# A change to a kernel

A Trainium2 kernel in raw Bass. Each change is traced through the code before it is run; then its result is given, and at the end why.

## The inputs

From the reference program:

~~~python
D_MODEL = 1024
BATCH = 1
SEQ = 1024
DEPTH = 2
CHUNK = 64
HEAD_DIM = 64
N_MIXERS = 2
SWA_Q_HEADS = 16
SWA_KV_HEADS = 4
SWA_WINDOW = 128
SWA_WIN_CHUNKS = SWA_WINDOW // CHUNK
FOX_HEADS = 16
FOX_QBLOCK = 128
D_FF = -(-8 * D_MODEL // (3 * 256)) * 256
ROPE_THETA = 10000.0
RMS_EPS = 1e-6
NEG_INF = -1e30
N_A_LAYERS = (DEPTH + 1) // 2
N_B_LAYERS = DEPTH // 2
kernel_name = "hybrid_swa_sink_fox_trunk"
_drawn_inputs = setup_inputs
def setup_inputs(seed: int = 0) -> dict:
    key = jax.random.key(seed)
    ks = jax.random.split(key, 16)
    f32 = jnp.float32
    D = D_MODEL
    swa_in_w = (SWA_Q_HEADS + 2 * SWA_KV_HEADS) * HEAD_DIM
    fox_in_w = 3 * FOX_HEADS * HEAD_DIM + FOX_HEADS
    x = jax.random.normal(ks[0], (BATCH, SEQ, D), f32)
    norm_mix = 1.0 + 0.05 * jax.random.normal(ks[1], (DEPTH, D), f32)
    norm_ffn = 1.0 + 0.05 * jax.random.normal(ks[2], (DEPTH, D), f32)
    swa_w_in = jax.random.normal(ks[3], (N_A_LAYERS, D, swa_in_w), f32) * D ** -0.5
    swa_sinks = jax.random.normal(ks[4], (N_A_LAYERS, SWA_Q_HEADS), f32)
    swa_w_out = jax.random.normal(ks[5], (N_A_LAYERS, SWA_Q_HEADS * HEAD_DIM, D), f32) * (SWA_Q_HEADS * HEAD_DIM) ** -0.5
    fox_w_in = jax.random.normal(ks[6], (N_B_LAYERS, D, fox_in_w), f32) * D ** -0.5
    fox_f_bias = (jnp.linspace(1.0, 6.0, FOX_HEADS, dtype=f32)[None, :]
                  + 0.1 * jax.random.normal(ks[7], (N_B_LAYERS, FOX_HEADS), f32))
    fox_w_out = jax.random.normal(ks[8], (N_B_LAYERS, FOX_HEADS * HEAD_DIM, D), f32) * (FOX_HEADS * HEAD_DIM) ** -0.5
    ffn_w_gate_up = jax.random.normal(ks[9], (DEPTH, D, 2 * D_FF), f32) * D ** -0.5
    ffn_w_down = jax.random.normal(ks[10], (DEPTH, D_FF, D), f32) * D_FF ** -0.5
    norm_final = 1.0 + 0.05 * jax.random.normal(ks[11], (D,), f32)
    return {"x": x, "norm_mix": norm_mix, "norm_ffn": norm_ffn,
            "swa_w_in": swa_w_in, "swa_sinks": swa_sinks, "swa_w_out": swa_w_out,
            "fox_w_in": fox_w_in, "fox_f_bias": fox_f_bias, "fox_w_out": fox_w_out,
            "ffn_w_gate_up": ffn_w_gate_up, "ffn_w_down": ffn_w_down,
            "norm_final": norm_final}
def setup_inputs(seed=0):
    import zlib
    import numpy as np
    out = dict(_drawn_inputs(seed))
    spreads = {}
    factors = {'swa_sinks': 8.0}
    for name, (base, spread) in spreads.items():
        noise = np.random.default_rng([zlib.crc32(name.encode()), seed]).standard_normal(out[name].shape)
        drawn = base * np.exp(spread * noise) if base else spread * noise
        out[name] = __import__('jax').numpy.asarray(drawn.astype(out[name].dtype))
    for name, factor in factors.items():
        out[name] = (out[name] * factor).astype(out[name].dtype)
    return out
~~~

## The kernel

This version passes the check below. Parts that the changes do not touch are left out, as marked.

~~~python
import numpy as np
from contextlib import ExitStack
import concourse.bass as bass
from concourse import mybir
FP32 = mybir.dt.float32
F32R = mybir.dt.float32r
BF16 = mybir.dt.bfloat16
ALU = mybir.AluOpType
ACT = mybir.ActivationFunctionType
AX = mybir.AxisListType
P = 128
SEQ = 1024
D = 1024
KD = D // P
TT = SEQ // P
HALF = SEQ // 2
HD = 64
CHUNK = 64
SWA_Q, SWA_KV = 16, 4
GQ = SWA_Q // SWA_KV
FOX_H = 16
D_FF = 2816
FT = D_FF // P
# ... lines 24 to 27 left out
KH = KD // 2
# ... lines 29 to 32 left out
SCALE = HD ** -0.5
BIG = 1e30
def trunk(nc, x, norm_mix, norm_ffn, swa_w_in, swa_sinks, swa_w_out, fox_w_in, fox_f_bias, fox_w_out,
          w_gate_up, w_down, norm_final, rope, masks, out):
    ctx = ExitStack()
    with ctx:
        base = (nc.sbuf_base + 63) // 64 * 64
        def at(name, kib, shape, dt=FP32):
            return nc.alloc_sbuf_tensor_at(name, shape, dt, offset=base + int(kib * 1024))
        x_t = at("x_t", 0, [P, KD, SEQ])
# ... lines 43 to 79 left out
        gate_out = [at(f"gate_out{i}", 4 * i, [P, SEQ]) for i in range(2)]
        hid_out = [at(f"hid_out{i}", 8 + 4 * i, [P, SEQ]) for i in range(2)]
        a_raw = [at(f"a_raw{i}", 32 + 8 * i, [P, 2, KD, P]) for i in range(2)]
        a_sum = [at(f"a_sum{i}", 48 + 2 * i, [P, KH, P]) for i in range(4)]
        a_hi = [at(f"a_hi{i}", 56 + 4 * i, [P, KH, P], F32R) for i in range(7)]
        a_lo = [at(f"a_lo{i}", 58 + 4 * i, [P, KH, P], F32R) for i in range(7)]
        p1_keep = at("p1_keep", 84, [P, HALF])
        p5_keep = at("p5_keep", 86, [P, HALF])
        p57_keep = at("p57_keep", 88, [P, HALF])
        u2_keep = at("u2_keep", 90, [P, HALF])
        diag_ffn = at("diag_ffn", 84, [P, TT, P])
        rstd_ffn = at("rstd_ffn", 88, [P, SEQ])
        B_AT = (188, 172, 156, 140, 108, 132, 92)
        B_LO = (196, 180, 164, 148, 116, 124, 100)
# ... lines 94 to 101 stand in the diff
        SET_AT = (124, 132, 116, 172, 140, 148)
        set_hi = [at(f"set_hi{i}", k, [P, SEQ], F32R) for i, k in enumerate(SET_AT)]
        set_lo = [at(f"set_lo{i}", k + 4, [P, SEQ], F32R) for i, k in enumerate(SET_AT)]
        set_full = [at(f"set_full{i}", k + 4, [P, SEQ]) for i, k in enumerate(SET_AT)]
        d_even = [at(f"d_even{w}", 32 + 4 * w, [P, KD, P]) for w in range(4)]
        d_odd = [[at(f"d_odd{g}{w}", (108, 92)[g] + 4 * w, [P, KD, P]) for w in range(4)] for g in range(DG)]
        d_diff = [at(f"d_diff{i}", 84 + 2 * i, [P, KH, P]) for i in range(2)]
        d_full = [at(f"d_full{i}", B_LO[i], [P, KH, HALF]) for i in range(4)]
        t_out = at("t_out", 16, [P, 4, HALF])
# ... lines 111 to 122 left out
        gains = small("gains", [P, 5, KD])
# ... lines 124 to 150 left out
        def sem(name):
            return ctx.enter_context(nc.semaphore(name))
# ... lines 153 to 156 left out
        evac_done = sem("evac_done")
# ... lines 158 to 172 left out
        nat_done = sem("nat_done")
# ... lines 174 to 177 left out
        rstd_ready = sem("rstd_ready")
# ... lines 179 to 196 left out
        a_low = sem("a_low")
        prod_a = sem("prod_a")
        prod_b = sem("prod_b")
        p1_kept = sem("p1_kept")
        p5_kept = sem("p5_kept")
# ... lines 202 to 207 stand in the diff
        n_done = sem("n_done")
        t_dve = sem("t_dve")
        b_high = sem("b_high")
        b_low = sem("b_low")
# ... lines 212 to 227 left out
        x_stored = sem("x_stored")
# ... lines 229 to 238 left out
        C_END = C_F1 + KD
        def wait(eng, s, value):
            if not (isinstance(value, int) and value <= 0):
                eng.wait_ge(s, value)
# ... lines 243 to 249 stand in the diff
        D_BEFORE = {2: 0, 3: 1, 4: 3, 5: 2, 6: 4}
        D_TO = ((0, 0), (0, 0), (1, 1), (0, 1), (1, 1), (0, 1), (1, 0))
        D_SUM = {2: 0, 3: 1, 4: 2, 5: 3}
        D_SLOT = (0, 1, 2, 3, 0, 1, 2, 3, 0, 1, 2, 3, 0, 2)
        NORM_SEQ = {(0, None): 0, (1, 0): 1, (1, 1): 2, (2, None): 3, (3, 0): 4, (3, 1): 5, (4, None): 6}
# ... lines 255 to 264 left out
        def prod_at(r, i):
            return (prod_a, 2 * r + i + 1) if i < 2 else (prod_b, 5 * r + i - 1)
        def prod_bank(q, i):
            return bank[4 * q + P_BANK[i]]
        def a_block(q, i):
            if i in S_OF:
                return a_sum[S_OF[i]][:, :, :]
            strip, k0 = {0: (0, 0), 1: (0, KH), 6: (1, KH)}[i]
# ... lines 273 to 296 left out
        def half(h):
            return slice(h * HALF, (h + 1) * HALF)
# ... lines 299 to 419 left out
        def _(sp):
# ... lines 421 to 444 left out
            def load_cum(a, u):
                for e in range(2):
                    wait(sp, a.max_done, a.count(u - 1, e, a.steps - 1) + 1)
                    sp.dma_start(fox_cum(u, e)[:, :], cum_scr[bass.ds(2 * u + e, 1), :].to_broadcast([P, SEQ]))\
                        .then_inc(cum_in[e], 16)
            def load_v(a, u, b):
                wait(sp, a.pv_done, a.groups * (u - 1))
                sp.dma_start(fox_v_of(b)[:, :, :], fox_v[bass.ds(u * P, P), :, :]).then_inc(a.v_in[b], 16)
            def swap_halves(c):
                sp.wait_ge(evac_done, 2 * c + 2)
                wait(sp, c_ready, c)
# ... lines 456 to 470 left out
            def load_a(layer, j, q):
                r = FT * layer + j
                wait(sp, a_low, NP * (r - 1))
                sp.dma_start(a_raw[q][:, 0, :, :], strip(gu_view[layer], j)).then_inc(a_loaded[q], 16)
                sp.dma_start(a_raw[q][:, 1, :, :], strip(gu_view[layer], FT + j)).then_inc(a_loaded[q], 16)
            def store_hid(layer, j, q):
                sp.wait_ge(hid_done, 2 * (FT * layer + j + 1))
                sp.dma_start(hid_scr[:, bass.ds(j, 1), :], hid_out[q][:, :].unsqueeze(1)).then_inc(hid_stored[q], 16)
            def store_t(layer, i):
                sp.wait_ge(t_made, 4 * (KH * DG * layer + i + 1))
# ... lines 481 to 498 left out
            def load_down(layer, c0, stored_x):
# ... lines 500 to 508 left out
                def load_block(n):
# ... lines 510 to 514 left out
                    else:
                        from_dram = hid_half[:, 0 if i == 1 else 1, ks, half(1 if i == 5 else 0)]
                    if (m := d_last_use(n)) is None:
                        sp.wait_ge(*prod_at(last, D_SLOT[n]))
# ... lines 519 to 523 left out
                def load_d(m):
                    load_w(c0 + m, m % 2, view[:, KD * DG:FT, m * P:(m + 1) * P], D_REST, dw_raw)
                def load_x(i):
                    sp.dma_start(x_t[:, 2 * i:2 * i + 2, :], x_scr[:, 2 * i:2 * i + 2, :]).then_inc(x_ffn[i], 16)
                sp.wait_ge(a_low, NP * last)
                for w in range(2):
# ... lines 530 to 541 stand in the diff
                for w in range(4):
# ... lines 543 to 548 stand in the diff
                sp.wait_ge(*prod_at(last, 6))
                for w in range(4):
                    load_odd(1, w)
                for n in range(4, DSTEPS):
                    load_block(n)
# ... lines 554 to 573 left out
            def attention_loads(a):
                if a.fox:
                    sp.wait_ge(gate_stored, 16)
                    sp.wait_ge(stored[0], 16 * FOX_H + 16)
                    sp.wait_ge(x_stored, 16 * (2 * KD + 1))
# ... lines 579 to 599 left out
                sp.dma_start(x_t[:, 0:2, :], x_scr[:, 0:2, :]).then_inc(x_back[k], 16)
                for t0, t1 in ((2, 4), (4, 6), (6, KD)):
                    if a.fox and t0 == 2:
                        sp.wait_ge(a.pv_done, a.total)
                    sp.dma_start(x_t[:, t0:t1, :], x_scr[:, t0:t1, :]).then_inc(x_back[k + 1], 16)
# ... lines 605 to 627 left out
            sp.wait_ge(x_stored, 16)
# ... lines 629 to 653 left out
        def _(pool):
# ... lines 655 to 697 left out
            def down_sums(layer):
                base, last = DP * layer, FT * layer + FT - 1
                pool.wait_ge(a_low, NP * (last + 1))
                for g in range(DG):
                    for i in (2, 3, 4, 5):
                        for w in range(4):
                            even, odd = d_even[w], d_odd[g][w]
                            before = base + 28 * g + w
                            if i == 2:
# ... lines 707 to 710 left out
                                dst, in0, in1, op = a_sum[w][:, :, :], k_half(odd, 0), k_half(odd, 1), ALU.add
                            elif i == 3:
                                pool.wait_ge(d_alow, before + 4 * 2 + 1)
                                dst, in0, in1, op = a_sum[w][:, :, :], a_sum[w][:, :, :], k_half(even, 0), ALU.subtract
                            elif i == 4:
# ... lines 716 to 721 left out
                                dst, in0, in1, op = d_diff[w % 2][:, :, :], k_half(even, 0), k_half(odd, 0), ALU.subtract
                            else:
                                pool.wait_ge(d_alow, before + 4 * 3 + 1)
                                dst, in0, in1, op = a_sum[w][:, :, :], k_half(even, 1), a_sum[w][:, :, :], ALU.subtract
# ... lines 726 to 785 left out
        def _(act):
# ... lines 787 to 814 left out
            def value_copy(p, n, into, before=None):
                if before is not None:
                    act.wait_ge(stored[p], before)
                for h in range(2):
                    act.wait_ge(part_t, 2 * n + h + 1)
                    nc.scalar.activation(into[p][:, half(h)], bank[4 + h], ACT.Copy).then_inc(value_high, 1)
# ... lines 821 to 845 left out
            def probs_high(a, u, e, s):
# ... lines 847 to 850 left out
                wait(act, a.pv_done, a.groups * u + g - 1)
# ... lines 852 to 858 left out
                else:
                    nc.scalar.activation(swa_p[par][:, :], tb, ACT.Copy).then_inc(a.p_act, 1)
            def result_high(a, u, e, s):
                g = a.group(s)
                act.wait_ge(a.pv_done, a.groups * u + g + 1)
                if a.fox:
                    apart(act)
                    nc.scalar.activation(o_hi[g // 2][:, bass.ds(u, 1), g % 2 * 2 * P:(g % 2 + 1) * 2 * P],
                                         bank[O_BANK][:, 0:2 * P].unsqueeze(1), ACT.Copy).then_inc(a.oh_done, 1)
                else:
                    nc.scalar.activation(swa_out(o_hi, u, s), swa_result(), ACT.Copy).then_inc(a.oh_done, 1)
# ... lines 870 to 893 left out
            def update_out(c0, g, layer):
                k, r0 = g + 1, FT * layer
                for j in range(2 * KD):
# ... lines 897 to 899 left out
                    act.wait_ge(evac_done, 2 * (c0 + j) + 2)
                    if j == KD + 1:
                        act.wait_ge(nat_done, NORM_SEQ[k, 0])
                    elif j >= 2:
                        act.wait_ge(sq_used, SQ_USED[g] + j - 1 - (1 if j > KD + 1 else 0))
                    nc.scalar.activation(sq_ffn[j % 2][:, :], x_t[:, m, half(h)], ACT.Square).then_inc(sq_done, 1)
                    if h:
                        act.dma_start(x_scr[:, m, :], x_t[:, m, :]).then_inc(x_stored, 16)
                    if 0 <= j - 2 < NP:
                        weight_high(r0, 0, j - 2)
                    if j == KD + 1:
# ... lines 911 to 920 stand in the diff
                        c, m = c0 + 2 * i + p, 2 * i + p
                        for h in range(2):
                            act.wait_ge(evac_done, 2 * c + h + 1)
                            apart(act)
                            dst = (h_hi if c_next else x_fin)[:, bass.ds(m, 1), half(h)]
                            nc.scalar.activation(dst, x_t[:, bass.ds(m, 1), half(h)], ACT.Copy,
                                                 scale=gains[:, k + 1, bass.ds(m, 1)]).then_inc(hi_done, 1)
                            squares(m, k, h)
                        if c_next:
                            act.dma_start(x_scr[:, bass.ds(m, 1), :], x_t[:, bass.ds(m, 1), :]).then_inc(x_stored, 16)
# ... lines 931 to 937 left out
            def weight_high(r, q, i):
                if i in S_OF:
                    act.wait_ge(a_summed, 4 * r + i - 1)
                elif i != 1:
# ... lines 942 to 954 stand in the diff
            def down_weight_high(layer, c):
                g, i, w = d_split(c)
                if c >= NP:
                    act.wait_ge(d_prod, DP * layer + c - NP + 1)
                else:
                    act.wait_ge(*prod_at(FT * layer + FT - 1, c))
# ... lines 961 to 966 left out
                nc.scalar.activation(a_hi[c % NP][:, :, :], d_operand(g, i, w), ACT.Copy).then_inc(d_ahigh, 1)
            def down_block_high(layer, n):
                act.wait_ge(d_block_in[n % 4], d_loads(layer, n))
                nc.scalar.activation(b_hi[D_SLOT[n]][:, :, :], d_full[D_SLOT[n]][:, :, :], ACT.Copy).then_inc(d_bhigh, 1)
            def down_act(layer, c0):
                for c in range(DP):
                    if c % 4 == 2 and c // 4 + 2 < DSTEPS:
                        down_block_high(layer, c // 4 + 2)
                    if c + NP < DP:
                        down_weight_high(layer, c + NP)
                    if c in D_SET_TICK:
                        set_part_high(layer, D_SET_TICK.index(c))
# ... lines 979 to 989 stand in the diff
                act.wait_ge(c_done, 4 * r + 1)
                nc.scalar.activation(gate_out[q][:, half(0)], gate_out[q][:, half(0)], ACT.Silu).then_inc(silu_done, 1)
                act.wait_ge(*prod_at(r, 2))
                wait(act, p57_kept, r)
                nc.scalar.activation(p5_keep[:, :], bk(2), ACT.Copy).then_inc(p5_kept, 1)
                if not last:
                    weight_high(r + 1, 1 - q, 2)
                    weight_high(r + 1, 1 - q, 3)
# ... lines 998 to 1002 left out
                act.wait_ge(*prod_at(r, 4))
                wait(act, c_done, 4 * r)
                nc.scalar.activation(u2_keep[:, :], bk(4), ACT.Copy).then_inc(u2_kept, 1)
                if not last:
                    weight_high(r + 1, 1 - q, 4)
                    weight_high(r + 1, 1 - q, 5)
# ... lines 1009 to 1012 left out
                act.wait_ge(c_done, 4 * r + 3)
                nc.scalar.activation(gate_out[q][:, half(1)], gate_out[q][:, half(1)], ACT.Silu).then_inc(silu_done, 1)
                if not last:
                    weight_high(r + 1, 1 - q, 6)
                else:
                    down_weight_high(layer, 5)
# ... lines 1019 to 1030 stand in the diff
                    for q in range(2):
                        products_act(r0 + 2 * i + q, q)
                products_act(r0 + FT - 2, 0)
                products_act(r0 + FT - 1, 1, False, True, layer, c0)
                down_act(layer, c0)
            act.dma_start(gains[:, 0:1, :], norm_mix[0:1].rearrange("a (k p) -> p a k", p=P), allow_slow_non_contiguous=True).then_inc(gain_in, 16)
            for t in range(TT):
                ps, here = start_ps(t), (slice(None), slice(None), slice(t * P, (t + 1) * P))
                act.wait_ge(xin_t, t + 1)
                nc.scalar.activation(h_hi[here], ps, ACT.Copy)
                nc.scalar.activation(x_t[here], ps, ACT.Copy).then_inc(start_copy, 1)
# ... lines 1042 to 1045 left out
            act.dma_start(x_scr[:, :, :], x_t[:, :, :]).then_inc(x_stored, 16)
# ... lines 1047 to 1056 left out
            act.wait_ge(x_stored, 16)
# ... lines 1058 to 1064 left out
            nc.scalar.activation(wf_hi, wf_raw[:, :, :], ACT.Copy).then_inc(gate_w, 1)
# ... lines 1066 to 1098 left out
            act.wait_ge(x_stored, 16 * (2 * KD + 1))
# ... lines 1100 to 1112 left out
        def _(dve):
# ... lines 1114 to 1138 left out
            def norm_diag(k, part=None):
                norm_factor(k, part)
                diag, c = (diag_ffn if k % 2 else diag_lin), norm_cols(part)
                n = c.stop - c.start
                V.tensor_tensor(diag[:, c, :], ident[:, :].unsqueeze(1).to_broadcast([P, n, P]),
                                nat_y[:, c].unsqueeze(2).to_broadcast([P, n, P]), ALU.mult).then_inc(diag_done, 1)
# ... lines 1145 to 1157 left out
            def scores(a, u, e, s):
# ... lines 1159 to 1162 left out
                if a.fox:
# ... lines 1164 to 1166 left out
                    for i, t in enumerate(a.tiles[s]):
                        here = slice(fox_at(t), fox_at(t) + fox_w(t))
                        last = V.tensor_tensor_reduce(out=score[sl][:, here], in0=ps[:, here],
                                                      in1=fox_cum(u, e)[:, 0:fox_w(t)],
                                                      scale=SCALE, scalar=3.0e38, op0=ALU.add, op1=ALU.min,
# ... lines 1172 to 1184 left out
            def inverse(a, u, e, s):
# ... lines 1186 to 1191 left out
                else:
                    V.tensor_reduce(psum_l[sl][:, 1:4], swa_score[sl][:, P:4 * P].rearrange("p (b w) -> p b w", b=3),
                                    AX.X, ALU.add).then_inc(a.rows_done, 1)
# ... lines 1195 to 1199 left out
            def probs_copy(a, u, e, s):
                g = a.group(s)
                if a.fox and s:
                    wait(dve, a.pv_done, a.groups * u + g - 1)
# ... lines 1204 to 1207 left out
                if not a.fox and s % 2:
                    wait(dve, a.pv_done, a.groups * u + g - 1)
                    dve.wait_ge(a.t_done, a.fill(u, e, s) + 1)
                    V.tensor_copy(swa_p[g % 2][:, :], a.bank_of(e, s, 0)[0]).then_inc(a.p_dve, 1)
            def result_low(a, u, e, s):
                g = a.group(s)
                dve.wait_ge(a.oh_done, a.groups * u + g + 1)
                if a.fox:
                    at0 = (slice(None), bass.ds(u, 1), slice(g % 2 * 2 * P, (g % 2 + 1) * 2 * P))
                    V.tensor_tensor(o_lo[g // 2][at0], bank[O_BANK][:, 0:2 * P].unsqueeze(1), o_hi[g // 2][at0].bitcast(FP32),
                                    ALU.subtract).then_inc(a.o_free, 1)
# ... lines 1219 to 1248 left out
            def add_strip(c, m, p):
                for h in range(2):
                    dve.wait_ge(mm_done, 2 * c + h + 1)
                    xs = x_t[:, bass.ds(m, 1), half(h)]
                    V.tensor_tensor(xs, bank[2 * p + h].unsqueeze(1), xs, ALU.add).then_inc(evac_done, 1)
            def update_out(c0, layer, back, k):
                for j in range(2 * KD):
# ... lines 1256 to 1261 left out
                    V.tensor_tensor(x_t[:, m, half(h)], bank[j % 4], x_t[:, m, half(h)], ALU.add).then_inc(evac_done, 2)
                    if j < 2 * KD - 2:
                        low(c0 + j + 2, j % 2)
                    if 0 <= j - 2 < NP:
# ... lines 1266 to 1280 stand in the diff
                        dve.wait_ge(hi_done, 2 * k + h + 1)
                        V.scalar_tensor_tensor(out=h_lo[:, k, half(h)], in0=x_t[:, k, half(h)],
                                               scalar=gains[:, 2, k:k + 1], in1=h_hi[:, k, half(h)].bitcast(FP32),
                                               op0=ALU.mult, op1=ALU.subtract).then_inc(h_ready, 1)
# ... lines 1285 to 1289 left out
                        low_part(m - 1)
                if c_next:
                    low_part(KD - 1)
            def weight_low(r, q, i):
# ... lines 1294 to 1330 stand in the diff
                    .then_inc(set_low, 1)
            def hidden_mixed(layer, r, i):
                n, (even, odd) = 4 * (KH * DG * layer + i), hid_out
                dve.wait_ge(hid_done, 2 * (r + 1))
                wait(dve, t_stored, 16 * (KH * DG * layer + i))
                V.tensor_tensor(t_out[:, 0, :], even[:, half(1)], even[:, half(0)], ALU.subtract).then_inc(t_made, 1)
                V.tensor_tensor(t_out[:, 1, :], odd[:, half(1)], even[:, half(1)], ALU.subtract).then_inc(t_made, 1)
                dve.wait_ge(t_made, n + 1)
                V.tensor_tensor(t_out[:, 2, :], odd[:, half(1)], t_out[:, 0, :], ALU.subtract).then_inc(t_made, 1)
                dve.wait_ge(t_made, n + 3)
                V.tensor_tensor(t_out[:, 3, :], odd[:, half(0)], t_out[:, 2, :], ALU.subtract).then_inc(t_made, 1)
# ... lines 1342 to 1352 left out
            def down_dve(layer, c0):
                base = DP * layer
                for c in range(DP):
# ... lines 1356 to 1358 left out
                    if c < 4:
                        dve.wait_ge(x_ffn[D_PAIRS[w]], 16 * (layer + 1))
                    dve.wait_ge(d_prod, base + c + 1)
                    wait(dve, d_add, base + c - 3)
                    V.tensor_tensor(x_t[:, m, half(h)], d_bank(c), x_t[:, m, half(h)], ALU.add).then_inc(d_add, 1)
                    if c % 4 == 2 and c // 4 + 2 < DSTEPS:
                        down_block_low(layer, c // 4 + 2)
                    if c + NP < DP:
                        down_weight_low(layer, c + NP)
                    if c in D_SET_TICK:
                        set_part_low(layer, D_SET_TICK.index(c))
                    if c in D_W_TICK:
                        d_low(c0 + D_W_TICK.index(c), D_W_TICK.index(c))
            def products_dve(r, j, q, first=False, last=False, layer=0, c0=0):
# ... lines 1373 to 1388 stand in the diff
                V.tensor_tensor(p57_keep[:, :], bk(3), p5_keep[:, :], ALU.add).then_inc(p57_kept, 1)
                if not last:
                    weight_low(r + 1, 1 - q, 3)
                else:
                    down_weight_low(layer, 0)
                    down_block_low(layer, 0)
                    down_weight_low(layer, 1)
                    down_weight_low(layer, 2)
# ... lines 1397 to 1434 stand in the diff
                with dve.Fori(1, KH * DG) as i:
                    for q in range(2):
                        products_dve(r0 + 2 * i + q, 2 * i + q, q)
                    hidden_mixed(layer, r0 + 2 * i + 1, i)
                with dve.Fori(KH * DG, FT // 2 - 1) as i:
                    for q in range(2):
                        products_dve(r0 + 2 * i + q, 2 * i + q, q)
                products_dve(r0 + FT - 2, FT - 2, 0)
                products_dve(r0 + FT - 1, FT - 1, 1, False, True, layer, c0)
                down_dve(layer, c0)
            V.memset(eps_c[:, :], EPS)
            for t in range(TT):
                here = (slice(None), slice(None), slice(t * P, (t + 1) * P))
                dve.wait_ge(start_copy, t + 1)
                V.tensor_tensor(h_lo[here], start_ps(t), h_hi[here].bitcast(FP32), ALU.subtract).then_inc(h_ready, 1)
                wait(dve, start_sum, t)
                V.tensor_tensor_reduce(out=work_c[:, :], in0=start_x[t][:, :], in1=start_x[t][:, :], scale=1.0, scalar=0.0,
                                       op0=ALU.mult, op1=ALU.add, accum_out=start_ssq[:, t:t + 1]).then_inc(start_sum, 1)
# ... lines 1453 to 1456 left out
            dve.wait_ge(rstd_ready, 2)
            def rope_finish(c):
# ... lines 1459 to 1461 left out
                V.tensor_tensor(work_b[:, :], work_b[:, :], rope_sin[:, :], ALU.mult).then_inc(sin_done, 1)
                dve.wait_ge(sin_done, c + 1)
                dve.wait_ge(cos_done, c + 1)
                if c == 0:
                    dve.wait_ge(x_stored, 16)
                if c < SWA_Q // 2:
                    V.scalar_tensor_tensor(out=swa_q[:, c, :], in0=work_b[:, :], scalar=-1.0, in1=rope_part[:, :],
                                           op0=ALU.mult, op1=ALU.subtract).then_inc(c_ready, 1)
# ... lines 1470 to 1472 left out
            for c in range(SWA_IN - SWA_V):
# ... lines 1474 to 1478 left out
                if c == 2:
# ... lines 1480 to 1483 left out
                    V.tensor_scalar(sinks[:, :], sinks[:, :], -1.0, None, ALU.mult).then_inc(const_ready, 1)
            for p in range(SWA_V):
                c = SWA_IN - SWA_V + p
                wait(dve, value_high, 2 * p)
# ... lines 1488 to 1500 left out
            dve.wait_ge(rstd_ready, 6)
            dve.wait_ge(gate_w, 1)
            V.memset(wf_both[:, :, FOX_H:2 * FOX_H].bitcast(FP32), 0.0).then_inc(gate_w, 1)
            V.tensor_tensor(wf_lo, wf_raw[:, :, :], wf_hi.bitcast(FP32), ALU.subtract).then_inc(gate_w, 1)
            def fox_in_strip(m, p, scale=-1.0):
                wait(dve, part_low, m)
# ... lines 1507 to 1563 left out
        def _(pe):
# ... lines 1565 to 1596 left out
            def norm_bc(k, part=None):
                pe.wait_ge(diag_done, NORM_SEQ[k, part] + 1)
                diag = diag_ffn if k % 2 else diag_lin
                for h in range(2) if part is None else (part,):
                    T.matmul(bank[6 + h], ones[:, :], diag[:, 4 * h:4 * h + 4, :], start=True, stop=True)\
                        .then_inc(bc_done, 1)
# ... lines 1603 to 1646 left out
            def qk(a, u, e, s, b=0):
# ... lines 1648 to 1669 left out
                else:
                    for b in range(4):
                        c = 2 * s + b // 2
                        first = (c - 1) * CHUNK if c % 2 else c * CHUNK
# ... lines 1674 to 1759 left out
            def attention(a):
                pe.wait_ge(const_ready, 4)
                pe.wait_ge(evac_done, 2 * (C_O1 if a.fox else C_O0))
                pe.wait_ge(rstd_ready, 6 if a.fox else 2)
# ... lines 1764 to 1772 left out
            def out_projection(a, c0, k, layer):
# ... lines 1774 to 1778 left out
                for j in range(2, 2 * KD):
                    h, p = j // KD, j % 2
                    pe.wait_ge(w_split, c0 + j + 1)
                    if j >= 4:
                        pe.wait_ge(evac_done, 2 * (c0 + j - 3))
# ... lines 1784 to 1792 left out
            def product(r, q, i, blocks=None):
                pe.wait_ge(a_low, NP * r + i + 1)
                if blocks is not None:
                    pe.wait_ge(b_low, blocks + i + 1)
                if i == 4:
                    pe.wait_ge(p1_kept, r + 1)
# ... lines 1799 to 1803 left out
                for j in range(KH):
                    T.matmul(out_ps, a_hi[i][:, j, :], b_hi[i][:, j, :], start=not more and j == 0, stop=False,
                             skip_group_check=True)
                    T.matmul(out_ps, a_hi[i][:, j, :], b_lo[i][:, j, :], start=False, stop=False,
                             skip_group_check=True)
                    last = T.matmul(out_ps, a_lo[i][:, j, :], b_hi[i][:, j, :], start=False, stop=j == KH - 1,
                                    skip_group_check=True)
                last.then_inc(prod_at(r, i)[0], 1)
            def products(r, q):
                wait(pe, c_done, 4 * (r - 1))
                for i in range(NP):
                    product(r, q, i)
            def ffn(layer, c0, k):
                r0, b0 = FT * layer, NP * layer
                pe.wait_ge(evac_done, 2 * (c0 - 1))
# ... lines 1819 to 1829 stand in the diff
                    for q in range(2):
                        products(r0 + 2 * i + q, q)
                down_products(layer)
                def set_wait(h, k):
# ... lines 1834 to 1838 left out
            def down_products(layer):
                base, last = DP * layer, FT * layer + FT - 1
                for c in range(DP):
# ... lines 1842 to 1850 left out
                    elif w == 0:
                        pe.wait_ge(c_done, 4 * (last + i))
# ... lines 1853 to 1884 left out
            for h in range(2):
                for k in range(KD):
                    dst = bank[4 + h][0:3 * FOX_H, :]
# ... lines 1888 to 1896 left out
            pe.wait_ge(evac_done, 2 * C_END)
# ... lines 1898 to 1936 left out
~~~

## The check

Each version is built for the chip and then run in the instruction-level simulator with its race detector on. The run must end, and the outputs must be finite and agree with the reference within bounds. A version can fail by a data race, a semaphore race, a deadlock, NaN or inf, wrong values, a read of memory that it has not written, or a refusal by the build. The simulator fills memory that was never written with NaN and refuses most reads of bytes that still belong to an earlier tile. The race detector takes semaphore waits and drains, with what follows from them, as order. Queue order serves between TensorE's matmuls and transposes, except in the row-tile case below; on another engine it does not order a compute instruction's write after an earlier compute instruction's read, whatever the distance. It also counts as data races, when nothing orders them, two engines on one PSUM bank and 32-partition quadrant, reads included; two matmuls from different row tiles of one tiling mode into one bank and quadrant; and two Pool instructions in which different Q7 cores both read or both write the same 16 partitions, the cores being counted from each operand's start partition. A wait on an engine's compute instruction covers its earlier compute instructions. Most reads of SBUF or PSUM bytes last written under another tensor's name are refused, padding included.

## Change 1, to the kernel above

~~~diff
--- before.py
+++ after.py
@@ -94,8 +94,9 @@
         b_hi = [at(f"b_hi{i}", B_AT[i], [P, KH, HALF], F32R) for i in range(7)]
         b_lo = [at(f"b_lo{i}", B_LO[i], [P, KH, HALF], F32R) for i in range(7)]
         b_full = [None, None] + [at(f"b_full{i}", 100 if i == 2 else B_LO[i], [P, KH, HALF]) for i in range(2, 7)]
-        n00, n10, n01 = [at(f"n{w}", k0, [P, KH, HALF]) for w, k0 in (("00", 124), ("10", 132), ("01", 92))]
-        n11 = b_full[5]
+        n00 = at("n00", 124, [P, KH, HALF])
+        b_full[4] = at("b_full4", 132, [P, KH, HALF])
+        rstd_gu = at("rstd_gu", 24, [P, SEQ])
         dw_raw = [at(f"dw_raw{i}", 180 + 4 * i, [P, KD, P]) for i in range(2)]
         dw_hi = [at(f"dw_hi{i}", 188 + 4 * i, [P, KD, P], F32R) for i in range(2)]
         dw_lo = [at(f"dw_lo{i}", 196 + 4 * i, [P, KD, P], F32R) for i in range(2)]
@@ -202,6 +203,8 @@
         p57_kept = sem("p57_kept")
         u2_kept = sem("u2_kept")
         c_done = sem("c_done")
+        c_raw = sem("c_raw")
+        rstd_moved = sem("rstd_moved")
         silu_done = sem("silu_done")
         hid_done = sem("hid_done")
         hid_stored = [sem(f"hid_stored{i}") for i in range(2)]
@@ -243,7 +246,7 @@
         NP = 7
         P_BANK = (0, 2, 1, 3, 0, 1, 3)
         S_OF = {2: 0, 3: 1, 4: 2, 5: 3}
-        D_PAIRS = (3, 0, 1, 2)
+        D_PAIRS = (2, 0, 1, 3)
         D_SET_TICK = (33, 35, 37, 45, 51, 52)
         D_W_TICK = (53, 54)
         D_CHAIN = (0, 1, 0, 1, 1, 0, 1)
@@ -530,12 +533,11 @@
                     load_even(0, w)
                 sp.wait_ge(x_stored, stored_x)
                 sp.wait_ge(t_stored, 16 * KH * DG * (layer + 1))
-                load_x(3)
+                load_x(2)
                 store_hid(layer, FT - 2, 0)
                 sp.wait_ge(a_low, NP * (last + 1))
                 for w in range(2, 4):
                     load_even(0, w)
-                load_x(2)
                 for n in range(4):
                     load_block(n)
                 sp.wait_ge(*prod_at(last, 4))
@@ -543,6 +545,7 @@
                     load_odd(0, w)
                 store_hid(layer, FT - 1, 1)
                 load_x(0)
+                load_x(3)
                 for q in range(2):
                     sp.wait_ge(hid_stored[q], 16 * (FT // 2 * (layer + 1)))
                 load_x(1)
@@ -911,10 +914,12 @@
                         norm_root(k, 0)
                     if j == KD + 2:
                         norm_spread(k, 0)
+                    if j == KD + 3:
+                        scaled(n00, k, 0, 0).then_inc(n_done, 1)
                     if j == KD + 4:
-                        block_high(layer, 0)
+                        block_high(layer, k, 0)
                     if j == KD + 5:
-                        block_high(layer, 1)
+                        block_high(layer, k, 1)
             def update_ffn(c0, k, c_next=None):
                 def pair(i, ahead):
                     for p in range(2):
@@ -942,13 +947,25 @@
                     act.wait_ge(a_loaded[q], 16 * (r - q) + 32)
                 wait(act, *prod_at(r - 1, i))
                 nc.scalar.activation(a_hi[i][:, :, :], a_block(q, i), ACT.Copy).then_inc(a_high, 1)
-            def block_high(layer, i):
-                src = (n00, n10, b_full[2], b_full[3], b_full[4], n11, b_full[6])[i]
-                if i < 2 or i == 5:
-                    act.wait_ge(n_done, 4 * layer + (1, 2, 0, 0, 0, 4)[i])
-                if i >= 2:
-                    act.wait_ge(t_dve, 4 * layer + (0, 0, 1, 2, 3, 4, 4)[i])
-                nc.scalar.activation(b_hi[i][:, :, :], src[:, :, :], ACT.Copy).then_inc(b_high, 1)
+            def scaled(dst, k, kh, h):
+                for j in range(KH):
+                    m = KH * kh + j
+                    last = nc.scalar.activation(dst[:, j, :], x_t[:, m, half(h)], ACT.Copy, scale=gains[:, k, m:m + 1])
+                return last
+            def block_high(layer, k, i):
+                if i == 1:
+                    scaled(b_hi[1], k, 1, 0).then_inc(b_high, 1)
+                    return
+                if i == 5:
+                    act.wait_ge(t_dve, 4 * layer + 4)
+                    act.wait_ge(b_low, NP * layer + 5)
+                    scaled(b_hi[5], k, 1, 1).then_inc(b_high, 1)
+                    return
+                if i == 0:
+                    act.wait_ge(n_done, layer + 1)
+                else:
+                    act.wait_ge(t_dve, 4 * layer + {2: 1, 3: 3, 4: 2, 6: 4}[i])
+                nc.scalar.activation(b_hi[i][:, :, :], (b_full[i] if i else n00)[:, :, :], ACT.Copy).then_inc(b_high, 1)
             def set_part_high(layer, k):
                 act.wait_ge(set_in[k], 16 * (layer + 1))
                 nc.scalar.activation(set_hi[k][:, :], set_full[k][:, :], ACT.Copy).then_inc(set_high, 1)
@@ -979,11 +996,14 @@
                     if c in D_W_TICK:
                         act.wait_ge(d_prod, DP * layer + 4 * 13)
                         d_high(c0 + D_W_TICK.index(c), D_W_TICK.index(c))
+            def keep_first(r, q):
+                act.wait_ge(*prod_at(r, 0))
+                wait(act, c_done, 4 * r - 3)
+                nc.scalar.activation(p1_keep[:, :], prod_bank(q, 0), ACT.Copy).then_inc(p1_kept, 1)
             def products_act(r, q, first=False, last=False, layer=0, c0=0):
                 bk = lambda i: prod_bank(q, i)
-                act.wait_ge(*prod_at(r, 0))
-                wait(act, c_done, 4 * r - 3)
-                nc.scalar.activation(p1_keep[:, :], bk(0), ACT.Copy).then_inc(p1_kept, 1)
+                if not first:
+                    keep_first(r, q)
                 if not last and not first:
                     weight_high(r + 1, 1 - q, 0)
                     weight_high(r + 1, 1 - q, 1)
@@ -1019,12 +1039,19 @@
                     down_weight_high(layer, 6)
             def ffn(layer, c0, k):
                 r0 = FT * layer
+                for i in (2, 3, 4):
+                    block_high(layer, k, i)
+                weight_high(r0 + 1, 1, 0)
                 norm_root(k, 1)
-                for i in range(2):
-                    weight_high(r0 + 1, 1, i)
+                weight_high(r0 + 1, 1, 1)
+                keep_first(r0, 0)
+                for i in (5, 6):
+                    block_high(layer, k, i)
                 norm_spread(k, 1)
-                for i in range(2, NP):
-                    block_high(layer, i)
+                act.wait_ge(b_low, NP * layer + 6)
+                act.wait_ge(x_stored, 16 * (2 * KD * layer + KD + 1))
+                act.wait_ge(rstd_ready, 2 * k + 2)
+                nc.scalar.activation(rstd_gu[:, :], rstd_ffn[:, :], ACT.Copy).then_inc(rstd_moved, 1)
                 products_act(r0, 0, True)
                 products_act(r0 + 1, 1)
                 with act.Fori(1, FT // 2 - 1) as i:
@@ -1266,15 +1293,19 @@
                         weight_low(FT * layer, 0, j - 2)
                     if j == KD + 1:
                         norm_diag(k, 0)
-                    if j == KD + 3:
-                        dve.wait_ge(rstd_ready, 2 * k + 1)
-                        normed(layer, k, n00, 0, 0)
-                    if j == KD + 4:
-                        normed(layer, k, n10, 1, 0)
                     if j == KD + 5:
-                        block_low(layer, 0, n00)
+                        block_low(layer, k, 0)
                     if j == KD + 6:
-                        block_low(layer, 1, n10)
+                        block_low(layer, k, 1)
+                    if j == 2 * KD - 2:
+                        dve.wait_ge(evac_done, 2 * (c0 + j) + 2)
+                        first_minus(b_full[2], k, 0, n00, range(KH))
+                        dve.wait_ge(t_dve, 4 * layer + 1)
+                        for i in range(KH - 1):
+                            minus_part(b_full[4], k, 1, 1, b_full[2], i)
+                    if j == 2 * KD - 1:
+                        dve.wait_ge(evac_done, 2 * (c0 + j) + 2)
+                        minus_part(b_full[4], k, 1, 1, b_full[2], KH - 1).then_inc(t_dve, 1)
             def update_ffn(c0, c_next=None):
                 def low_part(k):
                     for h in range(2):
@@ -1294,37 +1325,41 @@
                 dve.wait_ge(a_high, NP * r + i + 1)
                 V.tensor_tensor(a_lo[i][:, :, :], a_block(q, i), a_hi[i][:, :, :].bitcast(FP32), ALU.subtract)\
                     .then_inc(a_low, 1)
-            def block_low(layer, i, src):
+            def minus_part(dst, k, kh, h, other, j):
+                m = KH * kh + j
+                return V.scalar_tensor_tensor(out=dst[:, j, :], in0=x_t[:, m, half(h)], scalar=gains[:, k, m:m + 1],
+                                              in1=other[:, j, :], op0=ALU.mult, op1=ALU.subtract)
+            def first_minus(dst, k, kh, other, js):
+                for j in js:
+                    last = minus_part(dst, k, kh, 1, other, j)
+                last.then_inc(t_dve, 1)
+            def block_low(layer, k, i):
                 dve.wait_ge(b_high, NP * layer + i + 1)
-                V.tensor_tensor(b_lo[i][:, :, :], src[:, :, :], b_hi[i][:, :, :].bitcast(FP32), ALU.subtract)\
-                    .then_inc(b_low, 1)
-            def normed(layer, k, dst, kh, h):
+                high_part = b_hi[i][:, :, :].bitcast(FP32)
+                if i in (1, 5):
+                    for j in range(KH):
+                        last = minus_part(b_lo[i], k, 1, 0 if i == 1 else 1, high_part, j)
+                else:
+                    if i == 4:
+                        dve.wait_ge(nat_done, NORM_SEQ[k, 1])
+                    last = V.tensor_tensor(b_lo[i][:, :, :], (b_full[i] if i else n00)[:, :, :], high_part, ALU.subtract)
+                last.then_inc(b_low, 1)
+            def blocks_dve(layer, k):
+                dve.wait_ge(n_done, layer + 1)
+                dve.wait_ge(t_dve, 4 * layer + 2)
+                V.tensor_tensor(b_full[3][:, :, :], b_full[4][:, :, :], n00[:, :, :], ALU.subtract).then_inc(t_dve, 1)
+                block_low(layer, k, 2)
+                block_low(layer, k, 3)
+                for i in range(2):
+                    weight_low(FT * layer + 1, 1, i)
+                block_low(layer, k, 4)
+                dve.wait_ge(b_low, NP * layer + 3)
                 for j in range(KH):
-                    m = KH * kh + j
-                    last = V.scalar_tensor_tensor(out=dst[:, j, :], in0=x_t[:, m, half(h)],
-                                                  scalar=gains[:, k, m:m + 1], in1=rstd_ffn[:, half(h)],
-                                                  op0=ALU.mult, op1=ALU.mult)
-                last.then_inc(n_done, 1)
-            def blocks_dve(layer, k):
-                n0, t0 = 4 * layer, 4 * layer
-                def mixed(dst, in0, in1):
-                    V.tensor_tensor(dst[:, :, :], in0[:, :, :], in1[:, :, :], ALU.subtract).then_inc(t_dve, 1)
-                dve.wait_ge(rstd_ready, 2 * k + 2)
-                normed(layer, k, n01, 0, 1)
-                dve.wait_ge(n_done, n0 + 3)
-                mixed(b_full[2], n01, n00)
-                dve.wait_ge(t_dve, t0 + 1)
-                normed(layer, k, n11, 1, 1)
-                block_low(layer, 2, b_full[2])
-                dve.wait_ge(n_done, n0 + 4)
-                mixed(b_full[3], n11, n01)
-                mixed(b_full[4], n11, b_full[2])
-                block_low(layer, 3, b_full[3])
-                dve.wait_ge(t_dve, t0 + 3)
-                mixed(b_full[6], n10, b_full[4])
-                block_low(layer, 4, b_full[4])
-                block_low(layer, 5, n11)
-                block_low(layer, 6, b_full[6])
+                    last = minus_part(b_full[6], k, 1, 0, b_full[4], j)
+                last.then_inc(t_dve, 1)
+                norm_diag(k, 1)
+                block_low(layer, k, 5)
+                block_low(layer, k, 6)
             def set_part_low(layer, k):
                 dve.wait_ge(set_high, D_REST * layer + k + 1)
                 V.tensor_tensor(set_lo[k][:, :], set_full[k][:, :], set_hi[k][:, :].bitcast(FP32), ALU.subtract)\
@@ -1373,16 +1408,20 @@
                 bk = lambda i: prod_bank(q, i)
                 gate_h = [gate_out[q][:, half(h)] for h in range(2)]
                 hid_h = [hid_out[q][:, half(h)] for h in range(2)]
+                def by_norm(x, h, n):
+                    dve.wait_ge(c_raw, 4 * r + n)
+                    V.tensor_tensor(x, x, rstd_gu[:, half(h)], ALU.mult).then_inc(c_done, 1)
                 if not last and not first:
                     weight_low(r + 1, 1 - q, 0)
                 dve.wait_ge(*prod_at(r, 1))
                 dve.wait_ge(p1_kept, r + 1)
                 wait(dve, hid_done, 2 * (r - 1))
-                V.tensor_tensor(gate_h[0], bk(1), p1_keep[:, :], ALU.add).then_inc(c_done, 1)
+                V.tensor_tensor(gate_h[0], bk(1), p1_keep[:, :], ALU.add).then_inc(c_raw, 1)
                 if not last:
                     if not first:
                         weight_low(r + 1, 1 - q, 1)
                     weight_low(r + 1, 1 - q, 2)
+                by_norm(gate_h[0], 0, 1)
                 dve.wait_ge(*prod_at(r, 3))
                 dve.wait_ge(p5_kept, r + 1)
                 wait(dve, c_done, 4 * r - 2)
@@ -1397,38 +1436,39 @@
                 dve.wait_ge(u2_kept, r + 1)
                 dve.wait_ge(p57_kept, r + 1)
                 wait(dve, hid_stored[q], 8 * (r - q))
-                V.tensor_tensor(hid_h[1], u2_keep[:, :], p57_keep[:, :], ALU.add).then_inc(c_done, 1)
+                V.tensor_tensor(hid_h[1], u2_keep[:, :], p57_keep[:, :], ALU.add).then_inc(c_raw, 1)
                 if not last:
                     weight_low(r + 1, 1 - q, 4)
                 else:
                     down_block_low(layer, 1)
                     down_weight_low(layer, 3)
+                by_norm(hid_h[1], 1, 2)
                 dve.wait_ge(*prod_at(r, 5))
-                V.tensor_tensor(gate_h[1], bk(5), u2_keep[:, :], ALU.add).then_inc(c_done, 1)
+                V.tensor_tensor(gate_h[1], bk(5), u2_keep[:, :], ALU.add).then_inc(c_raw, 1)
                 if not last:
                     weight_low(r + 1, 1 - q, 5)
                 else:
                     down_weight_low(layer, 4)
+                by_norm(gate_h[1], 1, 3)
                 dve.wait_ge(silu_done, 2 * r + 2)
                 dve.wait_ge(c_done, 4 * r + 3)
                 V.tensor_tensor(hid_h[1], hid_h[1], gate_h[1], ALU.mult).then_inc(hid_done, 1)
                 if last:
                     down_weight_low(layer, 5)
                 dve.wait_ge(*prod_at(r, 6))
-                V.tensor_tensor(hid_h[0], bk(6), u2_keep[:, :], ALU.add).then_inc(c_done, 1)
+                V.tensor_tensor(hid_h[0], bk(6), u2_keep[:, :], ALU.add).then_inc(c_raw, 1)
                 if not last:
                     weight_low(r + 1, 1 - q, 6)
+                by_norm(hid_h[0], 0, 4)
                 dve.wait_ge(c_done, 4 * r + 4)
                 V.tensor_tensor(hid_h[0], hid_h[0], gate_h[0], ALU.mult).then_inc(hid_done, 1)
                 if last:
                     down_weight_low(layer, 6)
             def ffn(layer, c0, k, stored_x):
                 r0 = FT * layer
-                norm_diag(k, 1)
-                for i in range(2):
-                    weight_low(r0 + 1, 1, i)
                 blocks_dve(layer, k)
                 dve.wait_ge(x_stored, stored_x)
+                dve.wait_ge(rstd_moved, layer + 1)
                 products_dve(r0, 0, 0, True)
                 products_dve(r0 + 1, 1, 1)
                 hidden_mixed(layer, r0 + 1, 0)
@@ -1819,11 +1859,13 @@
                 product(r0, 0, 0, b0)
                 norm_sums(k, 1)
                 product(r0, 0, 1, b0)
-                norm_bc(k, 1)
                 for i in range(2):
                     product(r0 + 1, 1, i)
                 for i in range(2, NP):
                     product(r0, 0, i, b0)
+                    if i == 3:
+                        norm_bc(k, 1)
+                pe.wait_ge(rstd_ready, 2 * k + 2)
                 for i in range(2, NP):
                     product(r0 + 1, 1, i)
                 with pe.Fori(1, FT // 2) as i:
~~~

### Trace

1. Inventory, in diff order.
   - Addresses: n10, n01 and n11 go; `n00` stays at 124, `b_full[4]` is rebound to 132, `rstd_gu` is new at 24.
   - Semaphores: `c_raw` and `rstd_moved` are new.
   - `D_PAIRS` becomes (2, 0, 1, 3); SP loads x pair 2 first and pair 3 after the last hid store.
   - ACT: `scaled` builds n00, b_hi[1] and b_hi[5]; `keep_first` is split out; `ffn` is reordered and copies rstd into `rstd_gu`.
   - DVE: `minus_part` builds blocks from x_t, two of them inside `update_out`; `by_norm` multiplies outputs by rstd.
   - PE: `norm_bc(k, 1)` moves behind product 3, followed by a wait on `rstd_ready`.

2. Algebra. rstd belongs to a token, and tokens are the free columns of each product. With unscaled N: b_full[2] = N01-N00; b_full[4] = N11-b_full[2]; b_full[3] = b_full[4]-n00 = N11-N01; b_full[6] = N10-b_full[4]. All four match the old definitions. The raw results are per half: gate_h[0] and hid_h[0] take `half(0)`, hid_h[1] and gate_h[1] take `half(1)`. p1, p57 and u2 stay raw and are only added, so the late factor is exact apart from rounding.

3. Counts. `t_dve` per layer: b_full[2] 1, b_full[4] 2, b_full[3] 3, b_full[6] 4. `block_high` waits 1, 3, 2, 4 for i = 2, 3, 4, 6, which agrees. `n_done` rises once per layer, and the waits use layer+1. `b_high` and `b_low` are still raised in order 0 to 6. For r=0, c_raw and c_done both run 1 to 4; the last r gives 4r+4. Both are raised by DVE alone.

4. Is x complete when `update_out` reads it? At j=14 the wait is `2 * (c0 + j) + 2`, so h=1, m=6 has landed. b_full[2] uses m=0..3 and b_full[4] uses m=4, 5, 6; m=7 follows at j=15 after its own evac wait. n00 is written by ACT at j=11, and DVE's `block_low(layer, k, 0)` at j=13 waited on b_high, which followed n_done. Those reads are ordered.

5. b_hi[5] lies on 132..140, the same bytes as the new b_full[4]. Its readers are block_high 4, b_full[3], b_full[6] and block_low 4. `act.wait_ge(t_dve, 4 * layer + 4)` and `act.wait_ge(b_low, NP * layer + 5)` cover the DVE readers, and block_low 4 had waited for ACT's own copy. b_lo[5] on 124..132 replaces n00; b_high at 6 implies block_high 3, which waited t_dve 3, the last reader. b_full[6] replaces b_full[2] at 100 after b_low 3 and t_dve 2.

6. `rstd_gu` is 4 KiB at 24..28, the bytes of x_t[6]. ACT reads x_t[6] in block_high 5, and queue order would not protect a later ACT write. `act.wait_ge(b_low, NP * layer + 6)` follows block_low 5, which waited for that ACT read, and it covers DVE's reads too. The x store is awaited at 16*9 for layer 0 and 16*25 for layer 1: one initial store, 8 per update_out, 8 from update_ffn between. t_out ends at 24, so nothing overwrites rstd_gu in the loop.

7. Reload. `load_x(3)` rewrites 24..32 after `store_hid(layer, FT - 1, 1)` waited for hid_done of the last strip, which covers the last by_norm. `load_x(2)` on 16..24 follows the wait for all t stores. DVE's first four waits now ask for pairs 2, 0, 1, 3 and SP supplies exactly that order. The m derived from D_PAIRS is in left-out lines.

8. The overlap at 84..92. Does early p1_keep destroy the diagonal? p1_keep is 84..86, diagonal columns 0..3; part 1 reads `diag[:, 4:8]` at 86..88. Part 0's matmul preceded the rstd evacuation ACT performed earlier. p5_keep is written after c_done 4r+1, hence after rstd_moved and the bank-7 copy. u2_keep and p57_keep cover rstd_ffn: p57 follows DVE's rstd_moved wait, and u2 follows ACT's c_done 4r+1 wait, which closes ACT's own read-then-write too.

9. Deadlock by hand, r0. PE product 0 needs b_low 1 and frees weight_high(r0+1, 0) and keep_first. norm_sums then lets norm_root and block_low 4 proceed. DVE does blocks 2 and 3, then two weight lows, so PE finishes (r0+1, 0..1) and (r0, 2..3). DVE then writes b_full[6] and the diagonal; PE norm_bc runs; ACT, past blocks 5 and 6, spreads and moves rstd. DVE adds and scales gate_h[0], c_done 1 comes, then p5_kept. The broadcast precedes products 5 and 6 on PE, so a wait on p5_kept or p57_kept there makes no cycle.

10. PSUM. norm_bc part 1 uses bank 7, and (r0+1, 3) uses bank 7 only after `rstd_ready, 2 * k + 2`. Product (r0+1, 1) in bank 6 follows b_low, hence ACT's part-0 spread. Product (r0+1, 0) in bank 4 can now run beside norm_root(k, 1), because its weight_high precedes the root; product 1's weight_high comes after it. The bank of the norm sums is in left-out lines, so no collision is established.

11. Earlier writes. b_full[2] at 100..108 is now written at j=14, while PE may run j=15; the out-projection operand addresses are left out. b_hi[2..4] are written by ACT after its j=15 evac wait, so those matmuls are over. b_lo[4] at 116 is guarded by `dve.wait_ge(nat_done, NORM_SEQ[k, 1])`. No printed tenant of 100..108 is live at j=14.

12. Build. ACT reads SBUF with a per-partition scale, and scalar_tensor_tensor takes a [P, 1] scalar and SBUF inputs; both forms existed before. The name "b_full4" is now given to two allocations. The Trainium skill does not say whether that is refused, so it decides nothing.

13. Weighing. No printed line yields a certain failure. The riskiest proved access is rstd_gu over x_t[6], closed by the b_low 6 wait with x_stored. What remains is the unseen tenant of 100..108 at j=14 and the unseen sums bank; either would be a data race. The forecast is a pass, with a race as the main alternative.

Verdict before the run: it passes the check (chance of passing: 64 in 100).

### Result

The version deadlocked.

~~~text
DeadlockException: Deadlock detected!
simulate(): machine quiescent with 33 timeline(s) still parked — deadlock:
  core 0 I-10220: parked on SemWait { wait: SyncWait { sync_type: semaphore, id: 158, ant_name: Some("p5_kept"), wait_mode: sem_ge_imm, wait_value: Some(1), wait_reg: None }, receive_overhead_ns: 29 }
  core 0 I-1307: parked on SemWait { wait: SyncWait { sync_type: semaphore, id: 154, ant_name: Some("a_low"), wait_mode: sem_ge_reg, wait_value: None, wait_reg: Some("Pool_tmp_1303") }, receive_overhead_ns: 8 }
  core 0 I-2491: parked on SemWait { wait: SyncWait { sync_type: semaphore, id: 161, ant_name: Some("c_done"), wait_mode: sem_ge_imm, wait_value: Some(1), wait_reg: None }, receive_overhead_ns: 8 }
~~~

## Trying a fix

The printed part of the message shows three of 33 parked timelines. One needs `c_done` 1: ACT in `products_act` for r=0, before the first Silu. So the add of `gate_h[0]` may be done, but `by_norm(gate_h[0], 0, 1)` is not. On DVE `weight_low(r + 1, 1 - q, 2)` stands between them and waits for `a_high` NP+3. ACT raises that in `weight_high(r + 1, 1 - q, 2)`, behind its `c_done` wait and the p5_keep copy: a cycle. The `p5_kept` 1 waiter is likely PE before product 5; Pool's `a_low` wait likely follows. The change set it off by raising `c_raw` at the add and `c_done` only behind the weight. Step 9 skipped that weight. A repair must scale before it. The other three weights are split by ACT without the `c_done` their `by_norm` raises, so they may stay.

~~~diff
--- before.py
+++ after.py
@@ -1418,9 +1418,9 @@
                 wait(dve, hid_done, 2 * (r - 1))
                 V.tensor_tensor(gate_h[0], bk(1), p1_keep[:, :], ALU.add).then_inc(c_raw, 1)
+                by_norm(gate_h[0], 0, 1)
                 if not last:
                     if not first:
                         weight_low(r + 1, 1 - q, 1)
                     weight_low(r + 1, 1 - q, 2)
-                by_norm(gate_h[0], 0, 1)
                 dve.wait_ge(*prod_at(r, 3))
                 dve.wait_ge(p5_kept, r + 1)
~~~

`by_norm` now needs only the add's own `c_raw` and `rstd_gu`, which `rstd_moved` covers, so `c_done` 1 comes before DVE asks for weight 2. Counts and their order stay the same, and no address moves. For the last strip the splits likely in left-out ACT lines precede the wait for 4r+3. What the deadlock could hide is a race in code that had not yet run, in layer 1 also one on the bank of the norm sums or on bytes 100 to 108 at j=14; these two rest on left-out lines. Chance of passing: 70 in 100.

The patched version passed the check.

The run confirms that scaling right after the add ends the deadlock and that no race follows; the patched version was not run on a chip. The waiters for `p5_kept` and `a_low` rest on left-out lines, marked likely. The patch cures the fault and keeps the late rstd factor. It gives up weight part 1 as work between add and scaling. The try says that a repair must scale before weight 2, which is too strong: moving `weight_high(r + 1, 1 - q, 2)` ahead of ACT's `c_done` wait would also open this cycle, untested.

## Why change 1 failed

The rule comes from the code: each engine takes its queue in order, and a semaphore wait passes only when the count arrives. In the kernel before change 1 the add itself raised `c_done`, ahead of the same `weight_low`. A chip would hang too: the cycle is in the program's own waits (not run).

The trace in hindsight. Step 9 went wrong. It says "DVE adds and scales gate_h[0], c_done 1 comes", as if the two stood together. The printed hunk has a weight call between them that runs even for `first`. Step 9 also placed `p5_kept` after `c_done` without asking what ACT issues behind it, so the cycle was readable.

Step 3 counted `c_raw` and `c_done` totals correctly, but totals do not show a reachable order.

Step 7 is also false where it says that SP supplies exactly the order 2, 0, 1, 3. The diff issues `load_x(2)`, `load_x(0)`, `load_x(3)` and then `load_x(1)`. This has no part in the deadlock: each pair has its own semaphore `x_ffn[i]`, and the patched version keeps the order.

Steps 11 and 13 kept a race at 100..108 and one on the norm sums' bank as open doubts, and step 12 the repeated name "b_full4". The patched version keeps all three and passed.

To carry over. When an increment that another engine waits for moves from one instruction to a later one on the same queue, list every wait now ahead of it. For each, check that its producer does not, directly or through other engines, stand behind a wait for the moved increment.
